# A change to a kernel

A Trainium2 kernel in raw Bass. Each change is traced through the code before it is run; then its result is given, and at the end why.

## The inputs

From the reference program:

~~~python
D_MODEL = 1024
BATCH = 1
SEQ = 512
DEPTH = 2
GRID_W = 64
CTX_LEN = 256
CHUNK = 128
A_GROUPS = 4
A_W = D_MODEL // 2
A_GROUP_DIM = A_W // A_GROUPS
B_HEAD_DIM = 64
B_W = D_MODEL // 2
B_HEADS = B_W // B_HEAD_DIM
WIN_H = 8
WIN_W = 16
MIX_IN = 2 * A_W + 3 * B_W
MIX_OUT = A_W + B_W
CONV_K = 31
CONV_W = D_MODEL
FFN = 4 * D_MODEL
N_EVEN = (DEPTH + 1) // 2
N_ODD = DEPTH // 2
EPS = 1e-6
NEG = -1e30
CHUNK_2 = 64
Q_BLOCK = 128
N_A_LAYERS = DEPTH // 2
N_B_LAYERS = DEPTH - N_A_LAYERS
HEAD_DIM = 64
FOX_HEADS = D_MODEL // HEAD_DIM
DIFF_HEADS = D_MODEL // (2 * HEAD_DIM)
DIFF_V_DIM = 2 * HEAD_DIM
D_FF = 2816
CONV_WIDTH = 3
ROPE_THETA = 10000.0
LN_EPS = 1e-5
RMS_EPS = 1e-5
DN_ALPHA = (2 * DEPTH) ** 0.25
DN_BETA = (8 * DEPTH) ** -0.25
_drawn_inputs = setup_inputs
def setup_inputs(seed=0):
    out = dict(first_inputs(seed))
    for name, value in second_inputs(seed + 1).items():
        if name != "x":
            out[name + "_2"] = value
    return out
def setup_inputs(seed=0):
    import zlib
    import numpy as np
    out = dict(_drawn_inputs(seed))
    spreads = {}
    factors = {'ctx': 83.264,
     'ln_v_g': 23.121,
     'b_sp': 10.768,
     'rpb': 64.0,
     'b_pw1': 8.0,
     'b_dw': 7.974,
     'ln_c_g': 5.343,
     'ln_c_b': 8.0,
     'b_pw2': 8.0,
     'b_lambda_2': 3.184,
     'b_subln_g_2': 83.556,
     'ffn_conv_b_2': 6.414,
     'c_ctx': 8.0}
    for name, (base, spread) in spreads.items():
        noise = np.random.default_rng([zlib.crc32(name.encode()), seed]).standard_normal(out[name].shape)
        drawn = base * np.exp(spread * noise) if base else spread * noise
        out[name] = __import__('jax').numpy.asarray(drawn.astype(out[name].dtype))
    for name, factor in factors.items():
        out[name] = (out[name] * factor).astype(out[name].dtype)
    return out
~~~

## The kernel

This version passes the check below. Parts that the changes do not touch are left out, as marked.

~~~python
import concourse.bass as bass
from concourse import mybir
from contextlib import ExitStack
F32 = mybir.dt.float32
F32R = mybir.dt.float32r
ALU = mybir.AluOpType
ACT = mybir.ActivationFunctionType
AX = mybir.AxisListType
ALPHA = (2 * 2) ** 0.25
NPLACE = 8
NRAW = 5
NEGV = -1e30
EPS = (1e-6, 1e-5)
# ... lines 14 to 19 left out
VC = {}
_at = 0
for _n, _w in VEC_LAYOUT:
    VC[_n] = _at
    _at += _w
NVEC = _at
# ... lines 26 to 30 left out
    def inc(self, *key, by=1):
        self.n += by
        self.at[key] = self.n
        return self.h, by
    def also(self, *key):
        self.at[key] = self.n
    def of(self, *key):
        return self.h, self.at[key] if Signal.sure else self.at.get(key, 0)
    def past(self, *key):
        return self.h, self.at.get(key, 0)
    def now(self):
        return self.h, self.n
# ... lines 43 to 45 left out
    def wait_ge(self, h, v):
        if self.had.get(id(h), 0) < v:
            self.e.wait_ge(h, v)
            self.had[id(h)] = v
class Counting:
    def then_inc(self, h, by):
        return self
    def wait_ge(self, h, v):
        return self
    def matmul(self, *a, **k):
        return self
# ... lines 57 to 59 left out
def program(nc, I, out):
    ctx = ExitStack()
    with ctx:
# ... lines 63 to 78 left out
        X = sb("X", [128, 8, 512])
        HHI = sb("HHI", [128, 8, 512], F32R)
        hofs = base[0]
        HLO = sb("HLO", [128, 8, 512], F32R)
# ... lines 83 to 98 left out
        ST = at("ST", [128, 3, 4, 540], F32, gofs + 6528)
        QV = at("QV", [128, 4, 1024], F32, qofs)
        ACC = sb("ACC", [128, 2048])
        VEC = sb("VEC", [128, NVEC])
# ... lines 103 to 105 left out
        MOD = sb("MOD", [128, 96])
        MODC = sb("MODC", [128, 16])
        AB = sb("AB", [128, 64])
        SM = sb("SM", [128, 64])
        CM = sb("CM", [128, 128])
        NRM = sb("NRM", [128, 48])
# ... lines 112 to 115 left out
        T = [at(f"T{i}", [128, 512], F32, sofs + 2048 * i)[:, :] for i in range(14)]
        S1, S2 = [at(f"S{i + 1}", [128, 512], F32, sofs + 2048 * (14 + i)) for i in range(2)]
        PS = [ctx.enter_context(nc.psum_tensor(f"PS{i}", [128, 512], F32)) for i in range(8)]
        def V(name, i=0, p=128):
            return VEC[0:p, VC[name] + i:VC[name] + i + 1]
        chunks, weights = [], []
        mods_behind = {}
        stage = {}
# ... lines 124 to 223 left out
        l_st = [signal(f"l_st{s}") for s in range(3)]
        l_sw = [signal(f"l_sw{s}") for s in range(2)]
        l_out = [signal(f"l_out{s}") for s in range(3)]
        gemm, stat, spread, mvec, msum, score, trans, pv, conv, row = [
            signal("p_" + n) for n in ("gemm", "stat", "spread", "mvec", "msum", "score", "trans", "pv", "conv", "row")]
        whi, aev, square, affine, ex, put, half_a, small_a, diag = [
            signal("a_" + n) for n in ("whi", "ev", "square", "affine", "exp", "put", "hi", "small", "diag")]
        wlo, dev, total, norm, centred, hlo, ff, mod, mcol, ab, soft, tile, tap, small_d = [
            signal("d_" + n) for n in ("wlo", "ev", "total", "norm", "centred", "hlo", "ff", "mod", "mcol", "ab", "soft", "tile",
                                       "tap", "small")]
        one, bias, pad, masked, taps = [signal("g_" + n) for n in ("one", "bias", "pad", "masked", "taps")]
        HALF = (slice(0, 256), slice(256, 512))
        GB = (0, 1, 2, 5, 6)
        where = {}
# ... lines 238 to 247 left out
        VF = [t[:, :] for t in T[0:4]]
# ... lines 249 to 265 left out
        BIAS_AT = [[] for _ in range(17)]
        for _n in range(8, 24):
            _p, _v, _o = BIAS[_n - 8]
            BIAS_AT[4 * _p + (0, 2, 3)[_v]].append(_n)
        CO, WD = Q1, VC["w_dw"]
# ... lines 271 to 276 stand in the diff
        PTB = at_t("PTB", [128, 4, 512], 7 * 2048)
        PTBS = [PTB, ACC[:, :].rearrange("p (j q) -> p j q", j=4)]
        SB = SM[:, 24:56]
        FOX_UNITS = []
# ... lines 281 to 292 left out
        ZC = [T[3], T[4], T[5], T[12], T[13]]
        GI = [(gi, mm) for gi, (g0, cnt) in enumerate(GRP) for mm in range(cnt)]
        RC, RS = T[12], T[13]
        LC = [[T[0], T[1]], [T[2], T[3]]]
        LD = [T[4], T[5]]
# ... lines 298 to 329 left out
        def ready_all(sig, *key):
            return lambda k, half: [(sig, key + (k,))]
        def ready_half(tr):
            def f(k, half):
                return [(hlo, (tr, k, h)) for h in ((0, 1) if half is None else (half,))]
            return f
        def src_of(hi, lo, ready, order=range(8)):
            return (lambda k: (hi[:, order[k], :], lo[:, order[k], :])), ready
        def mcol_of(l, which):
            return lambda m: MOD[:, 48 * l + 8 * which + m:48 * l + 8 * which + m + 1]
        NG = VC["norm_g"]
        def spec(mean, ecol, A, B, halves=True, keep=True, mods=None):
# ... lines 342 to 346 left out
        TR = {
# ... lines 348 to 361 left out
        def tensor(pe):
            free = {b: [] for b in range(8)}
            rot, ring = [0], [GB]
            def next_bank():
                rot[0] += 1
                return ring[0][rot[0] % len(ring[0])]
            def opened(b):
                for s, key in free[b]:
                    pe.wait_ge(*s.of(*key))
# ... lines 371 to 399 left out
            def lead(us, src, by, half=None, bs=None, mids=None):
                bs = bs or [next_bank() for _ in us]
                s0 = HALF[half].start if half is not None else 0
                w = 256 if half is not None else 512
                for k in range(8):
                    for b, (n, c0, M, key) in zip(bs, us):
                        if k == 0:
                            pe.wait_ge(*wlo.of(n))
                            if half != 1:
                                opened(b)
                        ins = three(PS[b][0:M, s0:s0 + w], n, c0, M, k, src, half, k == 7)
                    if mids and k in mids:
                        mids[k]()
                ins.then_inc(*gemm.inc("lead", us[0][3], half))
                for b, (n, c0, M, key) in zip(bs, us):
                    where[key] = b
                    gemm.also(*key)
                    gemm.also("w", n)
                    free[b] = [(by, key)]
                return bs
# ... lines 420 to 442 left out
            def ones_sum(o, x, start):
                return pe.e.matmul(o, x, ONE[:, 0:1], start=start, stop=True, skip_group_check=True)
            def spread_out(b, c, j, n, o=0):
                for q in range(n):
                    ins = pe.e.matmul(PS[b][:, o + q * 128:o + (q + 1) * 128],
                                      NRM[:, c + j + q:c + j + q + 1].to_broadcast([128, 128]), IDT[:, :], start=True, stop=True)
                return ins
            def stats(tr, half):
                q0 = 2 * half
# ... lines 452 to 502 left out
            def tail(tr, name, n0, src, pair, end=False, begun=False):
                if not begun:
                    if pair:
                        lead([(n0, 0, 128, (name, 0, None)), (n0, 128, 128, (name, 1, None))], src, dev)
                    else:
                        feat(n0, 0, src, (name, 0, None), dev)
                        feat(n0, 128, src, (name, 1, None), dev)
                    feat(n0 + 1, 0, src, (name, 2, None), dev)
                    feat(n0 + 1, 128, src, (name, 3, None), dev)
                for half in (0, 1):
                    for m in range(4, 8):
                        mid, at_k = None, None
                        if half and m == 4:
                            mid, at_k = lambda: stats(tr, 0), 3
                        if half and m == 6:
                            mid, at_k = lambda: spreads(tr, 0), 2
                        feat(n0 + m // 2, m % 2 * 128, src, (name, m, half), dev, half=half, mid=mid, at_k=at_k)
                    gemm.also("free", tr, half)
                if end:
                    stats(tr, 1)
# ... lines 523 to 709 left out
            def ffn(l, tr, after):
                n = stage["ffn%d" % l]
                h = src_of(HHI, HLO, ready_half(tr))
                for qd in range(4):
                    name = ("f", l, qd)
                    gemm.also("gfree", l, qd)
                    g = src_of(GHI, GLO, ready_all(ff, "g", l, qd))
# ... lines 717 to 723 left out
                    if qd == 3:
                        tail(after, ("o", l), n, g, False)
                    else:
                        pairs(("o", l, qd), n, 4, g, dev)
                    n += 4
                gemm.also("gdone", l)
            ffn(0, "t0", "t1")
            n = stage["pw1"]
# ... lines 732 to 749 stand in the diff
                feat(n + m, 0, h, ("glu", m, 0), ff)
# ... lines 751 to 783 stand in the diff
            h = src_of(HHI, HLO, ready_half("t3"))
            head("t3", [(n, 0, 16, ("gate",))], [(n + 1, 128 * u, 128, ("fq", u)) for u in range(2)], h, dev, n + 2)
            for u in range(2):
                free[where["fq", u]] = [(aev if u else dev, ("fq", u))]
# ... lines 788 to 790 left out
            na = stage["aout"]
            src = src_of(GHI, GLO, ready_all(soft, "bout"))
            def between():
# ... lines 794 to 799 left out
                for k in range(6):
                    for m in range(3):
                        if k == 0:
                            where["aout", m, None] = next_bank()
                            opened(where["aout", m, None])
# ... lines 805 to 1026 left out
        def scalar(act):
# ... lines 1028 to 1034 left out
            def ahead(n):
                while made[0] <= reach(n):
                    split(made[0])
                    made[0] += 1
            def copy(key, dst, M=128, N=512, name=None, func=ACT.Copy, s0=0, view=lambda x: x, **kw):
                act.wait_ge(*gemm.of(*key))
                act.e.activation(dst, view(PS[where[key]][0:M, s0:s0 + N]), func, **kw).then_inc(*aev.inc(*(name or key)))
            def feed(tr, m, half):
                sl = slice(0, 512) if half is None else HALF[half]
# ... lines 1044 to 1055 left out
            def apply(tr, half, k):
                sp, sl = TR[tr], HALF[half]
# ... lines 1058 to 1077 left out
            def tail(tr, name, n, evac=None, begun=False):
                for m in range(4):
                    if m % 2 == 0 and not (begun and m == 0):
                        ahead(n + m // 2)
                    if evac:
                        evac(m, None)
                    feed(tr, m, None)
                ahead(n + 2)
                for m in range(4, 8):
                    if evac:
                        evac(m, 0)
                    feed(tr, m, 0)
                for m in range(4, 8):
                    if m == 6:
                        ahead(n + 3)
                    if m >= 6:
                        apply(tr, 0, 2 * m - 12)
                        apply(tr, 0, 2 * m - 11)
                    if evac:
                        evac(m, 1)
                    feed(tr, m, 1)
                for k in range(4, 8):
                    apply(tr, 0, k)
# ... lines 1101 to 1181 left out
            for i in range(20):
# ... lines 1183 to 1204 left out
                if i >= 16:
# ... lines 1206 to 1208 left out
                    act.e.activation(HHI[:, g, :], UT[:, g, :], ACT.Copy).then_inc(*half_a.inc("a", g))
            tail("t0", "wout", stage["wout"], begun=True)
            def ffn(l, tr, after):
                n = stage["ffn%d" % l]
                for qd in range(4):
# ... lines 1214 to 1216 left out
                    for m in range(8):
# ... lines 1218 to 1222 left out
                        copy((name, m), T[q % 3], name=("z", l, q))
# ... lines 1224 to 1227 left out
                        act.e.activation(GHI[:, m, :], T[3 + q % 3], ACT.Copy).then_inc(*half_a.inc("g", l, q))
                    n += 4
                    if qd == 3:
                        tail(after, ("o", l), n)
# ... lines 1232 to 1235 left out
            ffn(0, "t0", "t1")
            n = stage["pw1"]
            def glu(m):
                if m >= 3:
                    act.wait_ge(*ff.of("glu", m - 3, 0))
# ... lines 1241 to 1252 stand in the diff
                ahead(n + m)
                glu(m)
                if m >= 4:
                    squares(m - 4)
# ... lines 1257 to 1287 stand in the diff
            act.wait_ge(*small_d.of("fmin"))
            act.e.activation(CTS[0:16, :], CTS[0:16, :], ACT.Exp).then_inc(*small_a.inc("fexp"))
            act.wait_ge(*small_a.now())
            act.e.activation(CTS[0:16, :], CTS[0:16, :], ACT.Ln, bias=1.0).then_inc(*small_a.inc("fln"))
            act.wait_ge(*gemm.of("gdone", 1))
            copy(("fq", 1), G1[:, 1, :], scale=-0.125)
            ahead(n + 2)
            copy(("fk", 1), G2[:, 1, :])
# ... lines 1296 to 1304 left out
            act.wait_ge(*hlo.of("t3", 7, 1))
# ... lines 1306 to 1312 left out
            def b_put(i, o):
# ... lines 1314 to 1318 left out
                act.e.activation(PTBS[o][:, 0:t + 1, t * 128:(t + 1) * 128], s, ACT.Copy).then_inc(*put.inc("b", i, o))
# ... lines 1320 to 1448 left out
        def vector(dve):
# ... lines 1450 to 1478 left out
            def ahead(n):
                modulate(n)
                while made[0] <= reach(n):
                    split(made[0])
                    made[0] += 1
            def copy(key, dst, *w, M=128, N=512, scale=None, view=lambda x: x):
                dve.wait_ge(*gemm.of(*key))
                for s, k in w:
                    dve.wait_ge(*s.of(*k))
                if scale is None:
                    ins = dve.e.tensor_copy(dst, view(PS[where[key]][0:M, 0:N]))
                else:
                    ins = dve.e.tensor_scalar(dst, PS[where[key]][0:M, 0:N], scale, None, ALU.mult)
                ins.then_inc(*dev.inc(*key))
            def newton(v, y, a, name):
                dve.wait_ge(*norm.now())
                dve.e.tensor_scalar(y.bitcast(mybir.dt.int32), v.bitcast(mybir.dt.int32), -0.5, 1597463007.0,
                                    ALU.mult, ALU.add).then_inc(*norm.inc(*name, "guess"))
                for r in range(3):
                    dve.wait_ge(*norm.now())
                    dve.e.tensor_tensor(a, y, y, ALU.mult).then_inc(*norm.inc(*name, r, 0))
                    dve.wait_ge(*norm.now())
                    dve.e.scalar_tensor_tensor(out=a, in0=a, scalar=-0.5, in1=v, op0=ALU.mult, op1=ALU.mult).then_inc(
                        *norm.inc(*name, r, 1))
                    dve.wait_ge(*norm.now())
                    dve.e.scalar_tensor_tensor(out=y, in0=a, scalar=1.5, in1=y, op0=ALU.add, op1=ALU.mult).then_inc(
                        *norm.inc(*name, r, 2))
                norm.also(*name, "y")
# ... lines 1507 to 1509 left out
                dve.e.tensor_scalar(v, PS[b][:, 0:n], 1.0 / nfeat, EPS[ecol], ALU.mult, ALU.add).then_inc(*norm.inc(*name, "read"))
                newton(v, NRM[:, c + 4:c + 4 + n], NRM[:, c + 8:c + 8 + n], name)
            def stats(tr, half):
                q0, c = 2 * half, 24 * half
                v, y, a2, mu = (NRM[:, c + 4 * j:c + 4 * j + 2] for j in range(4))
# ... lines 1515 to 1518 left out
                    dve.e.tensor_scalar(mu, PS[3][:, 4 + q0:6 + q0], 1.0 / 1024, None, ALU.mult).then_inc(*norm.inc(tr, half, "mean"))
                    dve.wait_ge(*norm.now())
                    dve.e.tensor_tensor(a2, mu, mu, ALU.mult).then_inc(*norm.inc(tr, half, "square"))
# ... lines 1522 to 1530 left out
            def feed(tr, m, half):
                sl = slice(0, 512) if half is None else HALF[half]
# ... lines 1533 to 1539 left out
                        dve.e.tensor_tensor(S1[:, :], X[:, 0, :], X[:, 1, :], ALU.add).then_inc(*total.inc(tr, "mean", 1))
# ... lines 1541 to 1543 left out
                        dve.e.tensor_tensor(S1[:, sl], S1[:, sl], X[:, m, sl], ALU.add).then_inc(*total.inc(tr, "mean", m, half))
# ... lines 1545 to 1547 left out
            def low(tr, half, k):
                sl = HALF[half]
# ... lines 1550 to 1558 left out
                ins.then_inc(*hlo.inc(tr, k, half))
            def apply(tr, half, k):
                sp, b, sl = TR[tr], (4, 7)[half], HALF[half]
                q = 8 * half + k
                if sp["mods"] and k == 0 and half == 0:
# ... lines 1564 to 1568 left out
                    dve.e.scalar_tensor_tensor(out=AB[:, 16:24], in0=MOD[:, c:c + 8], scalar=1.0, in1=VEC[:, g0:g0 + 8],
                                               op0=ALU.add, op1=ALU.mult).then_inc(*ab.inc(tr))
                    dve.wait_ge(*ab.now())
                t = CT[q % 4]
                dve.wait_ge(*spread.of(tr, half))
                if q >= 4:
                    dve.wait_ge(*affine.of(tr, *divmod(q - 4, 8), "h" if sp["halves"] else "x"))
                else:
                    dve.wait_ge(*affine.past(before_of(tr), 1, 4 + q, "h"))
                if sp["mods"]:
                    dve.wait_ge(*(hlo.of(tr, (q - 4) % 8, (q - 4) // 8) if q >= 4 else hlo.past(before_of(tr), 4 + q, 1)))
                if sp["mean"]:
                    dve.e.tensor_tensor(t, X[:, k, sl], PS[b][:, 256:512], ALU.subtract).then_inc(*centred.inc(tr, half, k, "c"))
                    dve.wait_ge(*centred.now())
                    dve.e.tensor_tensor(t, t, PS[b][:, 0:256], ALU.mult).then_inc(*centred.inc(tr, half, k))
                else:
                    if sp["keep"]:
                        t = X[:, k, sl]
                    dve.e.scalar_tensor_tensor(out=t, in0=X[:, k, sl], scalar=sp["A"](k), in1=PS[b][:, 0:256], op0=ALU.mult,
                                               op1=ALU.mult).then_inc(*centred.inc(tr, half, k))
                lag = 1 if sp["mean"] else 2
                if sp["halves"]:
# ... lines 1591 to 1595 left out
            def head(tr, n):
                stats(tr, 1)
                for k in range(8):
                    apply(tr, 1, k)
                columns()
                ahead(n)
# ... lines 1602 to 1612 stand in the diff
                ahead(n + 2)
                for m in range(4, 8):
                    piece(m, 0)
                stats(tr, 0)
                piece(4, 1)
                piece(5, 1)
                for m in (6, 7):
                    apply(tr, 0, 2 * m - 12)
                    apply(tr, 0, 2 * m - 11)
                    piece(m, 1)
                if end:
                    stats(tr, 1)
                for k in range(4, 8):
                    apply(tr, 0, k)
                ahead(n + 3)
            def gated(tr, name, gate, n_bank=512):
                def upd(m, half):
                    w = 512 if half is None else 256
                    sl = slice(0, 512) if half is None else HALF[half]
                    dve.wait_ge(*gemm.of(name, m, half))
                    dve.wait_ge(*dev.now())
                    dve.e.scalar_tensor_tensor(out=X[:, m, sl], in0=PS[where[name, m, half]][:, 0:w], scalar=gate(m), in1=X[:, m, sl],
# ... lines 1635 to 1637 left out
            def scaled(tr, name, al):
                def upd(m, half):
                    w = 512 if half is None else 256
                    sl = slice(0, 512) if half is None else HALF[half]
                    dve.wait_ge(*gemm.of(name, m, half))
                    dve.wait_ge(*dev.now())
                    dve.wait_ge(*hlo.now())
                    dve.wait_ge(*affine.past(before_of(tr) if tr else "", 1, 7, "x"))
# ... lines 1646 to 1650 left out
            dve.e.tensor_tensor(SC[:, :], SM[:, 0:16], VEC[:, VC["c"]:VC["c"] + 16], ALU.mult).then_inc(*mcol.inc("sc"))
            for k in range(1, 8):
                dve.wait_ge(*square.of("x0", k))
                dve.wait_ge(*total.now())
                dve.e.tensor_tensor(S2[:, :], S2[:, :], SQ[k % 4], ALU.add).then_inc(*total.inc("x0", k))
# ... lines 1656 to 1797 left out
            def ffn(l, tr, after):
                n = stage["ffn%d" % l]
                for qd in range(4):
# ... lines 1801 to 1803 left out
                    for m in range(8):
# ... lines 1805 to 1817 left out
                        dve.e.tensor_tensor(GLO[:, m, :], y, GHI[:, m, :], ALU.subtract).then_inc(*ff.inc("g", l, qd, m))
# ... lines 1819 to 1821 left out
                    else:
                        for m in range(8):
# ... lines 1824 to 1828 left out
                            dve.e.scalar_tensor_tensor(out=X[:, m, :], in0=PS[where[("o", l, qd), m]][:, :], scalar=mcol_of(l, 5)(m),
                                                       in1=X[:, m, :], op0=ALU.mult, op1=ALU.add).then_inc(*dev.inc(("o", l, qd), m))
# ... lines 1831 to 1833 left out
            def glu(m):
                dve.wait_ge(*aev.of("glu", m, 1))
                dve.wait_ge(*gemm.of("glu", m, 0))
                dve.wait_ge(*pad.of(1))
                if m >= 4:
                    dve.wait_ge(*l_st[(m - 2) % 3].of(m - 2))
                    assert (2, 7) not in todo
                dve.e.scalar_tensor_tensor(out=YP[m][:, 15:527], in0=PS[where["glu", m, 0]][:, :], scalar=V("b_pw1", m), in1=T[m % 3],
                                           op0=ALU.add, op1=ALU.mult).then_inc(*ff.inc("glu", m, 0))
# ... lines 1843 to 1845 left out
            def one_tap(m, j):
                c = VC["w_dc"] + 31 * m + j
                c = VEC[:, c:c + 1]
                if j == 0:
                    dve.wait_ge(*ff.of("glu", m, 0))
                    dve.e.tensor_scalar(CO[:, m, :], YP[m][:, 0:512], c, V("b_dw", m), ALU.mult, ALU.add).then_inc(*tap.inc(m, j))
                else:
                    dve.wait_ge(*tap.of(m, j - 1))
                    dve.e.scalar_tensor_tensor(out=CO[:, m, :], in0=YP[m][:, j:j + 512], scalar=c, in1=CO[:, m, :], op0=ALU.mult,
                                               op1=ALU.add).then_inc(*tap.inc(m, j))
            def some(count):
                for _ in range(count):
                    if todo:
                        x = ([x for x in todo if x[0] != order[0]] or todo)[0]
# ... lines 1860 to 1880 stand in the diff
            head("t1", n)
            dve.wait_ge(*gemm.of("gdone", 0))
            glu(0)
            glu(1)
            for m in range(2, 8):
                ahead(n + m)
# ... lines 1887 to 1940 stand in the diff
            dve.wait_ge(*gemm.of("gate"))
            dve.wait_ge(*ff.of("g", 1, 3, 7))
            dve.e.tensor_scalar(LF[0:16, :], PS[where["gate",]][0:16, :], V("b_f", 0, 16), None, ALU.add).then_inc(*dev.inc("gate"))
            dve.wait_ge(*dev.now())
# ... lines 1945 to 1948 left out
            dve.e.scalar_tensor_tensor(out=LF[0:16, :], in0=LF[0:16, :], scalar=0.0, in1=CTS[0:16, :], op0=ALU.min,
                                       op1=ALU.subtract).then_inc(*small_d.inc("logsig"))
# ... lines 1951 to 1953 left out
            copy(("fq", 0), G1[:, 0, :], (gemm, ("gdone", 1)), scale=-0.125)
            ahead(n + 2)
            copy(("fk", 0), G2[:, 0, :])
# ... lines 1957 to 2099 left out
                dve.e.tensor_copy(OS[o], PS[3][:, :]).then_inc(*soft.inc("copy", p, o))
# ... lines 2101 to 2161 left out
        def gpsimd(pool):
            pool.e.memset(ONE[:, :], 1.0).then_inc(*one.inc(0))
            pool.wait_ge(*hlo.of("cx", 7))
            pool.wait_ge(*total.of("cx", 7))
            pool.e.memset(BH[:, 8, :], 0.0).then_inc(*bias.inc("zero"))
            for n in range(24):
# ... lines 2168 to 2170 left out
                for x, j in enumerate(TILES[(0, 1, 3)[v]]):
                    B = BH[:, n % 8, 128 * x:128 * x + 128]
                    M = MK[:, 32 * v + 16 * x:32 * v + 16 * x + 16]
                    B = B.rearrange("p (e r c) -> p e r c", e=2, c=8)
                    M = M.rearrange("p (e c) -> p e c", e=2).unsqueeze(2).to_broadcast([128, 2, 8, 8])
                    pool.e.tensor_tensor(B, M, B, ALU.subtract).then_inc(*bias.inc(n))
            pool.wait_ge(*gemm.of("gdone", 0))
            pool.wait_ge(*hlo.of("t1", 7, 1))
            for y in (YA[:, :, 0:15], YA[:, :, 527:544], YB[:, 0:15], YB[:, 527:544]):
                pool.e.memset(y, 0.0).then_inc(*pad.inc(1))
            for a in range(4):
                d = IDT[:, 32 * a:32 * a + 32]
                if a == 0:
                    pool.e.tensor_copy(DG[:, :], d).then_inc(*taps.inc("diag", a))
                else:
                    pool.wait_ge(*taps.now())
                    pool.e.tensor_tensor(DG[:, :], DG[:, :], d, ALU.add).then_inc(*taps.inc("diag", a))
            pool.wait_ge(*taps.now())
# ... lines 2189 to 2195 stand in the diff
            pool.wait_ge(*l_cm.of(0))
            for i in range(32):
                for o in (0, 1):
                    hh, t = i // 4 * 2 + o, 3 - i % 4
                    pool.wait_ge(*l_ck[hh % 6].of(hh))
# ... lines 2201 to 2204 left out
        def sync(sp):
            def fetch(i):
# ... lines 2207 to 2209 left out
                if i >= 8 and BEFORE[i] is not None:
                    sig, key = USE[BEFORE[i]]
                    sp.wait_ge(*sig.of(*key))
                place, done = (FIRST[i - 4], l_first[i - 4]) if 4 <= i < 8 else (RAW[RAWAT[i]], raw[RAWAT[i]])
                for a, m, src in pieces:
                    dst = place[:, :] if nk == 0 else place[:, 0:nk * n].rearrange("p (k c) -> p k c", c=n)[:, :, a:a + m]
                    sp.e.dma_start(dst, src).then_inc(*done.inc(i, by=16))
            def load(sig, dst, src, *key):
                sp.e.dma_start(dst, src).then_inc(*sig.inc(*(key or (0,)), by=16))
# ... lines 2219 to 2226 left out
            sp.wait_ge(*mvec.of(4))
# ... lines 2228 to 2234 left out
            def swap(key):
                q, src = ROPES.index(key), (G1 if key[0] == "dq" else G2)[:, key[1], :]
                sp.wait_ge(*aev.of(*key))
                if q >= 2:
                    sp.wait_ge(*ff.of("rope", q - 2))
# ... lines 2240 to 2243 left out
            swaps = {}
            for c, key in [(0, ("dk", 0)), (0, ("dk", 4)), (1, ("dq", 0)), (1, ("dq", 4))] + [u[:2] for u in DIFF_UNITS]:
                if key[0] != "dv":
                    swaps.setdefault(weights[stage["diff"] + c][0] + NRAW, []).append(key)
            stacks = {weights[stage["pw1"] + m][0] + NRAW: m for m in range(2, 8)}
# ... lines 2249 to 2255 stand in the diff
                            *l_st[m % 3].inc(m, by=16))
            i = 12
            cut = {"bh": weights[stage["wout"]][0] + NRAW + 1, "cm": weights[stage["wout"] + 1][0] + NRAW + 1}
            while i < len(chunks):
                if i == cut["bh"]:
                    sp.wait_ge(*bias.of(23))
                    load(l_cm, CM[:, :], I["cmask"])
                if i == weights[stage["diff"] - 3][0] + NRAW:
                    sp.wait_ge(*small_a.of("silu", 0, 21))
                    sp.wait_ge(*ff.of("c", 0, 2, 5))
# ... lines 2266 to 2274 left out
            sp.wait_ge(*affine.of("t7", 0, 7, "x"))
            load(l_out[0], outs[:, :, HALF[0]], X[:, :, HALF[0]])
            for c in range(2):
                sp.wait_ge(*affine.of("t7", 1, 4 * c + 3, "x"))
                load(l_out[1 + c], outs[:, 4 * c:4 * c + 4, HALF[1]], X[:, 4 * c:4 * c + 4, HALF[1]])
            for s in l_out:
                sp.wait_ge(*s.of(0))
# ... lines 2282 to 2302 left out
def kernel(**inputs):
# ... lines 2304 to 2314 left out
    parts = {
# ... lines 2316 to 2330 left out
        "eps": np.tile(np.array([[1e-6, 1e-5]], f32), (128, 1)),
# ... lines 2332 to 2368 left out
    I = {k[3:]: nc.dram_tensor(k, v.shape, mybir.dt.from_np(v.dtype), kind="ExternalInput").ap() for k, v in arrays.items()}
# ... lines 2370 to 2373 left out
~~~

## The check

Each version is built for the chip and then run in the instruction-level simulator with its race detector on. The run must end, and the outputs must be finite and agree with the reference within bounds. A version can fail by a data race, a semaphore race, a deadlock, NaN or inf, wrong values, a read of memory that it has not written, or a refusal by the build. The simulator fills memory that was never written with NaN and refuses most reads of bytes that still belong to an earlier tile.

## Change 1, to the kernel above

~~~diff
--- before.py
+++ after.py
@@ -271,6 +271,7 @@
         YB = at_t("YB", [128, 544], 12 * 2048)
         YP = [YA[:, 0, :], YA[:, 1, :]] + [YA[:, 2, :], YB[:, :]] * 3
         CV_TAPS, CV_ORDER = (31, 31, 8), (2, 3, 4, 0, 1, 5, 6, 7)
+        CZ, CR = [[T[b + q // 2][:, 256 * (q % 2):256 * (q % 2) + 256] for q in range(4)] for b in (3, 0)]
         CV_SQ = {m: T[6 + q % 4] for q, m in enumerate(CV_ORDER)}
         WB = [ACC[:, 1024 * i:1024 * i + 1024].rearrange("p (g b c) -> p g b c", g=4, b=8) for i in range(2)]
         LF, CTS, CKB, LB = T[0], T[1], [T[2], T[11], T[12], T[13], S1[:, :], S2[:, :]], T[3:7]
@@ -732,18 +733,21 @@
             h = src_of(HHI, HLO, ready_half("t1"))
             head("t1", [(n, 128 * u, 128, ("glu", 0, u)) for u in range(2)], [(n + 1, 128 * u, 128, ("glu", 1, u)) for u in range(2)],
                  h, ff, n + 2)
-            def taps_of(m):
-                b = where["cv", m] = next_bank()
+            def taps_of(m, half=None, mid=None):
+                b = where["cv", m, half] = next_bank()
                 opened(b)
                 pe.wait_ge(*taps.of(m))
                 pe.wait_ge(*l_st[m % 3].of(m))
+                s0, w = (0, 512) if half is None else (256 * half, 256)
                 q0 = 2 if m == 2 else 0
                 for q in range(q0, 8):
                     for g in range(4):
-                        ins = pe.e.matmul(PS[b][32 * g:32 * g + 32, :], WB[m % 2][:, g, q, :], ST[:, m % 3, g, 4 * q:4 * q + 512],
-                                          start=q == q0, stop=q == 7, skip_group_check=True)
-                ins.then_inc(*conv.inc(m))
-                free[b] = [(dev, ("cv", m))]
+                        ins = pe.e.matmul(PS[b][32 * g:32 * g + 32, 0:w], WB[m % 2][:, g, q, :],
+                                          ST[:, m % 3, g, 4 * q + s0:4 * q + s0 + w], start=q == q0, stop=q == 7, skip_group_check=True)
+                    if mid and q == 4:
+                        mid()
+                ins.then_inc(*conv.inc(m, half))
+                free[b] = [(dev, ("cv", m, half))]
             for u in range(2):
                 free[where["glu", u, 1]] = [(aev, ("glu", u, 1))]
             for m in range(2, 8):
@@ -751,33 +755,38 @@
                 feat(n + m, 128, h, ("glu", m, 1), aev)
                 if m >= 4:
                     taps_of(m - 2)
-            taps_of(6)
+            def sums_cv(half):
+                opened(3)
+                for m in (6, 7):
+                    pe.wait_ge(*dev.of("cv", m, half))
+                    for t in (2 * half, 2 * half + 1):
+                        ones_sum(PS[3][:, 4 + t:5 + t], CO[:, m, t * 128:(t + 1) * 128], False)
+                    pe.wait_ge(*square.of("cv", m, half))
+                    for t in (2 * half, 2 * half + 1):
+                        ins = ones_sum(PS[3][:, t:t + 1], CV_SQ[m][:, t * 128:(t + 1) * 128], False)
+                ins.then_inc(*stat.inc("cv", half))
+                free[3] = [(norm, ("cv", half, "read"))]
+            def spread_cv(half):
+                b, c = (4, 7)[half], 24 * half
+                pe.wait_ge(*norm.of("cv", half, "y"))
+                opened(b)
+                spread_out(b, c, 4, 2)
+                spread_out(b, c, 12, 2, 256).then_inc(*spread.inc("cv", half))
+                free[b] = [(centred, ("cv", half, 7, 1))]
+            taps_of(6, 0)
             pe.wait_ge(*total.of("cv", 5))
             opened(3)
             for t in range(4):
                 ones_sum(PS[3][:, t:t + 1], S2[:, t * 128:(t + 1) * 128], t == 0)
             for t in range(4):
                 ones_sum(PS[3][:, 4 + t:5 + t], S1[:, t * 128:(t + 1) * 128], False)
-            taps_of(7)
-            for m in (6, 7):
-                pe.wait_ge(*dev.of("cv", m))
-                for t in range(4):
-                    ones_sum(PS[3][:, 4 + t:5 + t], CO[:, m, t * 128:(t + 1) * 128], False)
-                pe.wait_ge(*square.of("cv", m))
-                for t in range(4):
-                    ins = ones_sum(PS[3][:, t:t + 1], CV_SQ[m][:, t * 128:(t + 1) * 128], False)
-            ins.then_inc(*stat.inc("cv"))
-            free[3] = [(norm, ("cv", "read"))]
-            pe.wait_ge(*norm.of("cv", "mean"))
-            opened(7)
-            spread_out(7, 0, 12, 4).then_inc(*spread.inc("cv", "mean"))
-            free[7] = [(centred, ("cv", 7, 0))]
-            pe.wait_ge(*norm.of("cv", "y"))
-            opened(4)
-            spread_out(4, 0, 4, 4).then_inc(*spread.inc("cv"))
-            free[4] = [(centred, ("cv", 7, 1))]
-            n, h = stage["pw2"], src_of(HHI, HLO, ready_all(hlo, "cv"))
-            lead([(n + m // 2, m % 2 * 128, 128, ("pw2", m, None)) for m in range(4)], h, dev)
+            taps_of(7, 0)
+            taps_of(6, 1, lambda: sums_cv(0))
+            taps_of(7, 1, lambda: spread_cv(0))
+            n, h = stage["pw2"], src_of(HHI, HLO, ready_half("cv"))
+            us = [(n + m // 2, m % 2 * 128, 128, ("pw2", m, None)) for m in range(4)]
+            bs = lead(us, h, dev, 0, mids={0: lambda: sums_cv(1), 5: lambda: spread_cv(1)})
+            lead(us, h, dev, 1, bs)
             tail("t2", "pw2", n, h, True, begun=True)
             ffn(1, "t2", "t3")
             n = stage["fox"]
@@ -1241,12 +1250,25 @@
                 copy(("glu", m, 1), T[m % 3], func=ACT.Sigmoid, bias=V("b_pw1", 8 + m))
             head("t1", n)
             act.wait_ge(*ff.of("sq", 0, 31))
-            def squares(q):
-                m = CV_ORDER[q]
-                act.wait_ge(*(tap.of(m, 30) if m < 2 else dev.of("cv", m)))
+            def squares(q, half=None):
+                m, sl = CV_ORDER[q], slice(0, 512) if half is None else HALF[half]
+                act.wait_ge(*(tap.of(m, 30) if m < 2 else dev.of("cv", m, half)))
                 if q >= 4:
                     act.wait_ge(*total.of("cv", CV_ORDER[q - 4]))
-                act.e.activation(CV_SQ[m], CO[:, m, :], ACT.Square).then_inc(*square.inc("cv", m))
+                act.e.activation(CV_SQ[m][:, sl], CO[:, m, sl], ACT.Square).then_inc(*square.inc("cv", m, half))
+            def biased(k):
+                act.wait_ge(*ab.of("gb"))
+                act.e.activation(X[:, k, :], X[:, k, :], ACT.Identity, bias=AB[:, 24 + k:25 + k]).then_inc(*affine.inc("cv", k, "b"))
+            def cv_out(half, k):
+                q, sl = 8 * half + k, HALF[half]
+                act.wait_ge(*centred.of("cv", half, k, 1))
+                if q >= 4:
+                    act.wait_ge(*hlo.of("cv", (q - 4) % 8, (q - 4) // 8))
+                act.e.activation(CR[q % 4], CZ[q % 4], ACT.Silu, scale=V("ln_c_g", k), bias=V("ln_c_b", k)).then_inc(
+                    *affine.inc("cv", half, k, "x"))
+                act.wait_ge(*affine.now())
+                act.wait_ge(*gemm.of("glu", 7, 1))
+                act.e.activation(HHI[:, k, sl], CR[q % 4], ACT.Copy).then_inc(*affine.inc("cv", half, k, "h"))
             glu(0)
             glu(1)
             for m in range(2, 8):
@@ -1257,31 +1279,23 @@
             squares(4)
             squares(5)
             ahead(n + 8)
-            squares(6)
-            squares(7)
+            for k in (0, 1, 2):
+                biased(k)
+            squares(6, 0)
+            for k in (3, 4, 5):
+                biased(k)
+            squares(7, 0)
+            for k in (6, 7):
+                biased(k)
+            squares(6, 1)
+            cv_out(0, 0)
+            squares(7, 1)
+            for k in range(1, 8):
+                cv_out(0, k)
             for k in range(8):
-                act.wait_ge(*centred.of("cv", k, 1))
-                if k >= 3:
-                    act.wait_ge(*hlo.of("cv", k - 3))
-                act.e.activation(T[k % 3], T[3 + k % 3], ACT.Silu, scale=V("ln_c_g", k), bias=V("ln_c_b", k)).then_inc(
-                    *affine.inc("cv", k, "x"))
-                act.wait_ge(*affine.now())
-                act.wait_ge(*gemm.of("glu", 7, 1))
-                act.e.activation(HHI[:, k, :], T[k % 3], ACT.Copy).then_inc(*affine.inc("cv", k, "h"))
-            def pw2_out(m, half):
-                w, s = (512, 0) if half is None else (256, 0)
-                q = m if half in (None, 0) else m + 4
-                if q < 3:
-                    act.wait_ge(*hlo.of("cv", 7))
-                if q >= 3:
-                    p = q - 3
-                    act.wait_ge(*dev.of("x", "t2", *((p, None) if p < 4 else (p, 0) if p < 8 else (p - 4, 1))))
-                if q == 0:
-                    act.wait_ge(*ab.of("gb"))
-                copy(("pw2", m, half), T[q % 3][:, 0:w], N=w, func=ACT.Identity, scale=mcol_of(1, 2)(m), bias=AB[:, 24 + m:25 + m],
-                     name=("pw2z", m, half))
-            tail("t2", "pw2", stage["pw2"], pw2_out, begun=True)
-            act.wait_ge(*dev.of("x", "t2", 7, 1))
+                cv_out(1, k)
+            ahead(stage["pw2"] + 1)
+            tail("t2", "pw2", stage["pw2"], begun=True)
             ffn(1, "t2", "t3")
             n = stage["fox"]
             head("t3", n)
@@ -1602,11 +1616,13 @@
                 columns()
                 ahead(n + 1)
                 columns()
-            def tail(tr, name, n, upd, end=False, begun=False):
+            def tail(tr, name, n, upd, end=False, begun=False, soon=False):
                 def piece(m, half):
                     upd(m, half)
                     feed(tr, m, half)
                 for m in range(4):
+                    if soon and m == 1:
+                        ahead(n + 1)
                     if m % 2 == 0 and not (begun and m == 0):
                         ahead(n + m // 2)
                     piece(m, None)
@@ -1860,21 +1876,23 @@
                         todo.remove(x)
                         order[0] = x[0]
                         one_tap(*x)
-            def out_of(m):
-                dve.wait_ge(*conv.of(m))
+            def out_of(m, half=None):
+                sl = slice(0, 512) if half is None else HALF[half]
+                dve.wait_ge(*conv.of(m, half))
                 if m == 2:
                     dve.wait_ge(*tap.of(2, CV_TAPS[2] - 1))
-                    dve.e.tensor_tensor(CO[:, m, :], CO[:, m, :], PS[where["cv", m]][:, :], ALU.add).then_inc(*dev.inc("cv", m))
+                    dve.e.tensor_tensor(CO[:, m, :], CO[:, m, :], PS[where["cv", m, half]][:, :], ALU.add).then_inc(*dev.inc("cv", m, None))
                     return
-                dve.e.tensor_scalar(CO[:, m, :], PS[where["cv", m]][:, :], V("b_dw", m), None, ALU.add).then_inc(*dev.inc("cv", m))
+                dve.e.tensor_scalar(CO[:, m, sl], PS[where["cv", m, half]][:, 0:sl.stop - sl.start], V("b_dw", m), None, ALU.add).then_inc(
+                    *dev.inc("cv", m, half))
             def totals(m):
                 if m == 2:
                     return
-                dve.wait_ge(*(tap.of(m, 30) if m < 2 else dev.of("cv", m)))
-                dve.wait_ge(*(dev.of("cv", 2) if m == 3 else total.now()))
+                dve.wait_ge(*(tap.of(m, 30) if m < 2 else dev.of("cv", m, None)))
+                dve.wait_ge(*(dev.of("cv", 2, None) if m == 3 else total.now()))
                 a, b = (CO[:, 2, :], CV_SQ[2]) if m == 3 else (S1[:, :], S2[:, :])
                 dve.e.tensor_tensor(S1[:, :], a, CO[:, m, :], ALU.add).then_inc(*total.inc("cv", m, "mean"))
-                dve.wait_ge(*square.of("cv", m))
+                dve.wait_ge(*square.of("cv", m, None))
                 dve.e.tensor_tensor(S2[:, :], b, CV_SQ[m], ALU.add).then_inc(*total.inc("cv", m))
                 if m == 3:
                     total.also("cv", 2)
@@ -1887,54 +1905,66 @@
                 some(9)
                 glu(m)
                 if m >= 4:
-                    some(8)
+                    some(8 if m < 7 else 100)
+                    if m == 7:
+                        totals(0)
+                        totals(1)
                     out_of(m - 2)
-                    if m < 7:
-                        totals(m - 2)
-            some(100)
-            for m in (0, 1, 5):
-                totals(m)
+                    totals(m - 2)
+            dve.e.tensor_tensor(AB[:, 24:32], VEC[:, VC["b_pw2"]:VC["b_pw2"] + 8], MOD[:, 64:72], ALU.mult).then_inc(*ab.inc("gb"))
             ahead(n + 8)
-            out_of(6)
-            out_of(7)
-            v, y, a2, mu = (NRM[:, 4 * j:4 * j + 4] for j in range(4))
-            dve.wait_ge(*stat.of("cv"))
-            dve.wait_ge(*spread.of("t1", 1))
-            dve.e.tensor_scalar(mu, PS[3][:, 4:8], 1.0 / 1024, None, ALU.mult).then_inc(*norm.inc("cv", "mean"))
-            dve.wait_ge(*norm.now())
-            dve.e.tensor_tensor(a2, mu, mu, ALU.mult).then_inc(*norm.inc("cv", "square"))
-            dve.wait_ge(*norm.now())
-            dve.e.scalar_tensor_tensor(out=v, in0=PS[3][:, 0:4], scalar=1.0 / 1024, in1=a2, op0=ALU.mult,
-                                       op1=ALU.subtract).then_inc(*norm.inc("cv", "read"))
-            dve.wait_ge(*norm.now())
-            dve.e.tensor_scalar(v, v, EPS[0], None, ALU.add).then_inc(*norm.inc("cv", "eps"))
-            newton(v, y, a2, ("cv",))
-            def cv_low(k):
-                dve.wait_ge(*affine.of("cv", k, "h"))
-                dve.e.tensor_tensor(HLO[:, k, :], T[k % 3], HHI[:, k, :], ALU.subtract).then_inc(*hlo.inc("cv", k))
-            for k in range(8):
-                t = T[3 + k % 3]
-                dve.wait_ge(*spread.of("cv", "mean"))
-                if k >= 3:
-                    dve.wait_ge(*affine.of("cv", k - 3, "x"))
-                dve.e.tensor_tensor(t, CO[:, k, :], PS[7][:, :], ALU.subtract).then_inc(*centred.inc("cv", k, 0))
+            def cv_stats(half):
+                q0, c = 2 * half, 24 * half
+                v, y, a2, mu = (NRM[:, c + 4 * j:c + 4 * j + 2] for j in range(4))
+                dve.wait_ge(*stat.of("cv", half))
+                dve.wait_ge(*spread.of("t1", half))
+                dve.e.tensor_scalar(mu, PS[3][:, 4 + q0:6 + q0], 1.0 / 1024, None, ALU.mult).then_inc(*norm.inc("cv", half, "mean"))
+                dve.wait_ge(*norm.now())
+                dve.e.tensor_tensor(a2, mu, mu, ALU.mult).then_inc(*norm.inc("cv", half, "square"))
+                dve.wait_ge(*norm.now())
+                dve.e.scalar_tensor_tensor(out=v, in0=PS[3][:, q0:q0 + 2], scalar=1.0 / 1024, in1=a2, op0=ALU.mult,
+                                           op1=ALU.subtract).then_inc(*norm.inc("cv", half, "read"))
+                dve.wait_ge(*norm.now())
+                dve.e.tensor_scalar(v, v, EPS[0], None, ALU.add).then_inc(*norm.inc("cv", half, "eps"))
+                newton(v, y, a2, ("cv", half))
+            def cv_low(q):
+                half, k = divmod(q, 8)
+                dve.wait_ge(*affine.of("cv", half, k, "h"))
+                dve.e.tensor_tensor(HLO[:, k, HALF[half]], CR[q % 4], HHI[:, k, HALF[half]], ALU.subtract).then_inc(
+                    *hlo.inc("cv", k, half))
+            def cv_norm(q):
+                half, k = divmod(q, 8)
+                b, sl, t = (4, 7)[half], HALF[half], CZ[q % 4]
+                dve.wait_ge(*spread.of("cv", half))
+                if q >= 4:
+                    dve.wait_ge(*affine.of("cv", (q - 4) // 8, (q - 4) % 8, "x"))
+                dve.e.tensor_tensor(t, CO[:, k, sl], PS[b][:, 256:512], ALU.subtract).then_inc(*centred.inc("cv", half, k, 0))
                 dve.wait_ge(*centred.now())
-                dve.wait_ge(*spread.of("cv"))
-                dve.e.tensor_tensor(t, t, PS[4][:, :], ALU.mult).then_inc(*centred.inc("cv", k, 1))
-                if k >= 2:
-                    cv_low(k - 2)
-            cv_low(6)
-            cv_low(7)
-            dve.e.tensor_tensor(AB[:, 24:32], VEC[:, VC["b_pw2"]:VC["b_pw2"] + 8], MOD[:, 64:72], ALU.mult).then_inc(*ab.inc("gb"))
+                dve.e.tensor_tensor(t, t, PS[b][:, 0:256], ALU.mult).then_inc(*centred.inc("cv", half, k, 1))
+            out_of(6, 0)
+            out_of(7, 0)
+            cv_stats(0)
+            out_of(6, 1)
+            cv_norm(0)
+            out_of(7, 1)
+            cv_norm(1)
+            cv_low(0)
+            for q in range(2, 16):
+                if q == 4:
+                    cv_stats(1)
+                cv_norm(q)
+                cv_low(q - 1)
+            cv_low(15)
             def pw2_add(m, half):
                 w = 512 if half is None else 256
                 sl = slice(0, 512) if half is None else HALF[half]
-                q = m if half in (None, 0) else m + 4
-                dve.wait_ge(*aev.of("pw2z", m, half))
+                dve.wait_ge(*gemm.of("pw2", m, half))
+                dve.wait_ge(*affine.of("cv", 7, "b"))
                 dve.wait_ge(*dev.now())
-                dve.e.tensor_tensor(X[:, m, sl], X[:, m, sl], T[q % 3][:, 0:w], ALU.add).then_inc(*dev.inc("pw2", m, half))
+                dve.e.scalar_tensor_tensor(out=X[:, m, sl], in0=PS[where["pw2", m, half]][:, 0:w], scalar=mcol_of(1, 2)(m),
+                                           in1=X[:, m, sl], op0=ALU.mult, op1=ALU.add).then_inc(*dev.inc("pw2", m, half))
                 dev.also("x", "t2", m, half)
-            tail("t2", "pw2", stage["pw2"], pw2_add, begun=True)
+            tail("t2", "pw2", stage["pw2"], pw2_add, begun=True, soon=True)
             ffn(1, "t2", "t3")
             n = stage["fox"]
             head("t3", n)
@@ -2189,7 +2219,7 @@
             pool.wait_ge(*msum.of(1, 2))
             for m in range(2, 8):
                 if m >= 4:
-                    pool.wait_ge(*conv.of(m - 2))
+                    pool.wait_ge(*conv.of(m - 2, None))
                 w = VEC[:, WD + 32 * m:WD + 32 * m + 32].unsqueeze(2).to_broadcast([128, 32, 32])
                 pool.e.tensor_tensor(WB[m % 2].rearrange("p g b c -> p (g b) c"), DG[:, :].unsqueeze(1).to_broadcast([128, 32, 32]), w,
                                      ALU.mult).then_inc(*taps.inc(m))
@@ -2249,7 +2279,7 @@
             def stack(m):
                 sp.wait_ge(*ff.of("glu", m, 0))
                 if m >= 5:
-                    sp.wait_ge(*conv.of(m - 3))
+                    sp.wait_ge(*conv.of(m - 3, None))
                 for g in range(4):
                     for a in range(4):
                         sp.e.dma_start(ST[32 * a:32 * a + 32, m % 3, g, :], YP[m][32 * g:32 * g + 32, a:a + 540]).then_inc(
~~~

### Trace

1. Hunks in diff order.
- H1: new views `CZ` (T[3], T[4] in 256-column halves) and `CR` (T[0], T[1]), four slots each.
- H2, tensor: `taps_of` gains `half` and `mid`; keys (m, half) on `conv`, ("cv", m, half) on `where` and on `dev` in `free`; PSUM columns 0:w.
- H3, tensor: `sums_cv` (bank 3, `stat`), `spread_cv` (banks 4 and 7, `spread`), reordered taps for m = 6, 7, two `lead` calls by half on shared banks `bs`.
- H4, scalar: `squares` by half, `biased` (writes X, reads `AB[:, 24:32]`), `cv_out` (CZ to CR to HHI).
- H5, scalar: new order; `pw2_out` and the wait `dev.of("x", "t2", 7, 1)` removed.
- H6, vector: `tail` gains `soon`.
- H7, vector: `out_of` and `totals` use the new keys.
- H8, vector: totals reordered, the `AB[:, 24:32]` product moved earlier, `cv_stats`/`cv_low`/`cv_norm`, `pw2_add` reads PSUM.
- H9, H10: pool and sync wait on `conv.of(.., None)`.

2. Keys. Pool waits for m-2 = 2..5 and sync for m-3 = 2..4; these taps run with `half=None`, so the keys exist. `total.of("cv", CV_ORDER[q-4])` for q = 4..7 names 2, 3, 4, 0, all produced. Closed.

3. Bank 3 flags. The first `ones_sum` carries `t == 0` as start; all others False. The Trainium skill (PSUM — Partial Sum Buffer) states that the first flag clears bits over the whole bank and later unflagged matmuls overwrite where clear and add where set. Columns 0..7 are first overwritten from S2/S1, then `sums_cv(0)` adds to 0, 1, 4, 5 and `sums_cv(1)` to 2, 3, 6, 7. Does `sums_cv(1)` write bank 3 while `cv_stats(0)` reads it? It begins with `opened(3)`, and `free[3]` is `(norm, ("cv", 0, "read"))`, the last reader of half 0. Ordered.

4. The two leads. Half 0 writes columns 0:256, half 1 columns 256:512 of the same four banks; half 0 finishes all k before half 1 begins, so a second clear loses no open sum. `three` is left out. `where` and `gemm.also(*key)` are overwritten by the second call, so `gemm.of("pw2", m, None)` means half 1. The mids use banks 3 and 7, outside `GB = (0, 1, 2, 5, 6)`. `spread_out(b, c, 4, 2)` puts y in 0:256 and `(b, c, 12, 2, 256)` puts mu in 256:512, which matches `cv_norm`.

5. Bank rotation. Call the successive banks r: cv6h0 r1, cv7h0 r2, cv6h1 r3, cv7h1 r4, lead r5..r8. With five banks r6, r7, r8 equal r1, r2, r3, and `opened` waits on `dev("cv",6,0)`, `("cv",7,0)`, `("cv",6,1)`, all issued before `cv_norm(0)`. No cycle there.

6. Deadlock across halves? `sums_cv(0)` needs out_of(6,0), out_of(7,0) and their squares; none needs cv6h1. `spread_cv(0)` needs `cv_stats(0)`, issued before out_of(6,1). Lead half 0: k=0 needs hlo(0,0) = `cv_low(0)`, after out_of(7,1), whose taps are complete. Mid 0 needs `square("cv",7,1)`: scalar runs it after `cv_out(0,0)`, which needs `cv_norm(0)` and, from earlier tensor work, `gemm.of("glu", 7, 1)`. `cv_stats(1)` at q=4 needs that mid. Mid 5 follows k=5, which needs `cv_low(5)`, issued after `cv_norm(6)`; `cv_norm(8)` needs the mid and comes after `cv_low(6)`. `opened(7)` waits on an entry from left-out code of "t1", earlier work. The chain is acyclic.

7. Vector loop at m=7: `some(100)`, totals(0), totals(1), out_of(5), totals(5). totals(0) needs squares(3), which scalar issues at m=7 and which needs `tap(0,30)`: done by the last `some(9)`, before `some(100)`. squares(4) needs `total("cv",2)` and `tap(1,30)`; squares(5) needs `dev("cv",5,None)`, issued after totals(1). out_of(5) needs `conv(5)`, which tensor issues before any wait on `total`. `total("cv",5)` is still last. Fine.

8. CZ/CR rings. `cv_norm(q)` rewrites slot q%4 after `affine "x"` of q-4; `cv_out` rewrites CR after `hlo` of q-4; `cv_low` reads after "h". First use: T[0], T[1] held the sigmoids read by vector glu(6), glu(7), which precede `centred` through cv_stats' `norm.now()` waits. HHI is rewritten after `gemm.of("glu",7,1)`. CV_SQ[6] = T[8], CV_SQ[7] = T[9] are guarded by total(4) and total(0). Covered.

9. `biased`. X is rewritten in place once `ab("gb")` arrives; the vector work on X for "t1" lies far earlier on that queue, and `pw2_add` waits `affine.of("cv", 7, "b")`, the last of the eight. Arithmetic: X + b·gate, then + PS·gate, equal to the old sum. Is X still read elsewhere? "t1" applies were consumed by the glu gemms whose results vector read before "gb".

10. The moved `AB[:, 24:32]` product reads `MOD[:, 64:72]`, which is layer 1, item 2 (48 + 16). It has no wait. Before, it stood after `ahead(n + 8)` and after the whole cv normalisation with many waits; now it stands before `ahead(n + 8)`, which calls `modulate(n)`. Are columns 64:72 written by then? `modulate`, `columns` and `mods_behind` are left out. Printed evidence: pool waits `msum.of(1, 2)` before building the first WB, so the sum for (1, 2) is signalled before taps(2), early in this stage; the vector step that writes columns 64:72 of MOD is not printed. Its neighbour before is the S2 add of totals(5), which touches neither operand. Any vector write of MOD earlier in the loop is followed by waits on later vector-dependent signals (`tap.of`, `dev.of`, `total.now`). The Trainium skill (VectorE: DVE Perf Modes) warns that a same-engine read after write needs a semaphore; no wait on `mod` or `mcol` is printed here, old or new. The point stays partly open.

11. Removed block. The waits of `pw2_out` on `hlo` and `dev` guarded T[0..2] as staging, now unused. The dropped `act.wait_ge(*dev.of("x","t2",7,1))` protected `T[q % 3]` before ffn's `copy`; T[0], T[1] were last read by `cv_low(15)`, and ffn copies follow a gemm that depends on "t2" halves, which depend on pw2, which needs hlo(7,1). Transitively ordered. `pw2_add` has one PSUM tensor input and a MOD pointer scalar, the legal form used in `gated`.

12. Weight splitting. Vector `ahead(n + 1)` at m=1 follows piece(0), which needs only the leads, whose chunks n, n+1 of pw2 were split by `ahead(n + 8)` if `reach` covers them; `reach` is left out, and the old lead needed the same chunks before any later `ahead`. Scalar's `ahead(pw2 + 1)` after `cv_out(1,7)` needs at most the leads to finish, and they need nothing later.

13. Weighing. No printed line gives a certain fault; rings, banks and flags close. The riskiest accesses are the bank-3 write of `sums_cv(1)`, closed by `opened(3)` on `norm("cv",0,"read")`, and the earlier read of `MOD[:, 64:72]`, which step 10 leaves partly open. Were that read premature it would show as a race or an unwritten read. A pass is forecast.

Verdict before the run: it passes the check (chance of passing: 66 in 100).

### Result

The version passed the check. It also gave the right result on a Trainium2 chip.

## Why change 1 passed

A near version failed with a data race:

~~~text
PsumBankConflict: PSUM bank conflict (core 0): PE WRITE(PS2) and the earlier DVE READ(PS2) both use PSUM bank 2, partitions 0-31, and nothing orders them: the earlier instruction is DVE instruction #742 and engine PE is only synchronized with DVE instructions through #739.
[cut]
~~~

From that version to this one:

~~~diff
--- before.py
+++ after.py
@@ -735,15 +735,13 @@
                  h, ff, n + 2)
             def taps_of(m, half=None, mid=None):
-                if half != 1:
-                    b = where["cv", m] = next_bank()
-                    opened(b)
-                    pe.wait_ge(*taps.of(m))
-                    pe.wait_ge(*l_st[m % 3].of(m))
-                b = where["cv", m]
+                b = where["cv", m, half] = next_bank()
+                opened(b)
+                pe.wait_ge(*taps.of(m))
+                pe.wait_ge(*l_st[m % 3].of(m))
                 s0, w = (0, 512) if half is None else (256 * half, 256)
                 q0 = 2 if m == 2 else 0
                 for q in range(q0, 8):
                     for g in range(4):
-                        ins = pe.e.matmul(PS[b][32 * g:32 * g + 32, s0:s0 + w], WB[m % 2][:, g, q, :],
+                        ins = pe.e.matmul(PS[b][32 * g:32 * g + 32, 0:w], WB[m % 2][:, g, q, :],
                                           ST[:, m % 3, g, 4 * q + s0:4 * q + s0 + w], start=q == q0, stop=q == 7, skip_group_check=True)
                     if mid and q == 4:
@@ -1884,7 +1882,8 @@
                 if m == 2:
                     dve.wait_ge(*tap.of(2, CV_TAPS[2] - 1))
-                    dve.e.tensor_tensor(CO[:, m, :], CO[:, m, :], PS[where["cv", m]][:, :], ALU.add).then_inc(*dev.inc("cv", m, None))
+                    dve.e.tensor_tensor(CO[:, m, :], CO[:, m, :], PS[where["cv", m, half]][:, :], ALU.add).then_inc(*dev.inc("cv", m, None))
                     return
-                dve.e.tensor_scalar(CO[:, m, sl], PS[where["cv", m]][:, sl], V("b_dw", m), None, ALU.add).then_inc(*dev.inc("cv", m, half))
+                dve.e.tensor_scalar(CO[:, m, sl], PS[where["cv", m, half]][:, 0:sl.stop - sl.start], V("b_dw", m), None, ALU.add).then_inc(
+                    *dev.inc("cv", m, half))
             def totals(m):
                 if m == 2:
~~~

The most fragile place is the split of the taps for m = 6 and 7 into halves. The tensor order is `taps_of(6, 0)`, `taps_of(7, 0)`, `taps_of(6, 1, ...)`, `taps_of(7, 1, ...)`, while vector `out_of(6, 0)` and `out_of(7, 0)` read the half-0 results. The passing code gives every half its own bank and waits for that bank's last reader: `b = where["cv", m, half] = next_bank()` then `opened(b)`. With five banks in `GB`, the four calls take four different banks.

The near version did both only `if half != 1`, so half 1 wrote columns `s0:s0 + w` = 256:512 of the bank that `out_of(m, 0)` reads in 0:256, without `opened(b)`. The message reports PE WRITE(PS2) against DVE READ(PS2), partitions 0-31, which fits `g` = 0. The pair is likely `taps_of(6, 1)` against `out_of(6, 0)`: the mid `sums_cv(0)` waits on `dev.of("cv", 6, 0)` only after q = 4, too late for q = 0, while its wait on `dev.of("cv", 7, 0)` comes early enough for `taps_of(7, 1)`.

The deciding rule is in the Trainium skill (PSUM — Partial Sum Buffer) and agrees with the message: two engines on one bank and quadrant collide even at disjoint columns. The near version on a chip: not run.

The trace in hindsight. Two steps slip in a detail. In step 11, `cv_low(15)` reads `CR[3]`, which lies in T[1] alone; T[0] is last read by `cv_low(13)`. In step 12, piece(0) does not need only the leads, since `pw2_add` also waits on `affine.of("cv", 7, "b")`. Neither slip changes the conclusion of its step. Step 5 decided it: four distinct banks for the tap halves, with r6, r7, r8 reopened through `opened`; step 3 closed bank 3 by `norm("cv", 0, "read")`. Step 5 treated the rotation as a cycle question and did not name the reader-against-writer collision that the separate banks prevent. Steps 4 (`three`), 6 (`opened(7)`), 10 (`modulate`) and 12 (`reach`) rested on left-out lines, and step 9 did not print the "t1" readers of X. The simulator pass settles the early read of `MOD[:, 64:72]` for the checker, and the chip run gave the right result.

To carry over. When a PSUM result is split into column halves and the first is evacuated before the second is produced, check that the second half either gets its own bank or waits for the first half's reader before its first matmul. Disjoint columns of one bank and quadrant do not separate two engines.
